# A change to a kernel

A Trainium2 kernel in raw Bass for eight cores. Each change is traced through the code before it is run; then its result is given, and at the end why.

## The inputs

From the reference program:

~~~python
D_MODEL = 1024
BATCH = 8
SEQ = 2048
DEPTH = 1
D_MIX = D_MODEL
FOX_HEADS = 8
FOX_HEAD_DIM = 64
FOX_WIDTH = FOX_HEADS * FOX_HEAD_DIM
MLSTM_HEADS = 4
MLSTM_HEAD_DIM = 128
MLSTM_WIDTH = MLSTM_HEADS * MLSTM_HEAD_DIM
MLSTM_CONV = 4
MLSTM_CHUNK = 64
Q_BLOCK = 128
IN_COLS = 3 * FOX_WIDTH + FOX_HEADS + 3 * MLSTM_WIDTH + 2 * MLSTM_HEADS + MLSTM_WIDTH
D_FF = 2816
FFN_CONV = 3
N_MOD = 6
EPS = 1e-6
def setup_inputs(seed: int = 0) -> dict:
    key = jax.random.key(seed)
    ks = jax.random.split(key, 24)
    f32 = jnp.float32
    nrm = lambda k, shape: jax.random.normal(k, shape, f32)
    x = nrm(ks[0], (BATCH, SEQ, D_MODEL))
    c = nrm(ks[1], (BATCH, D_MODEL))
    w_ada = nrm(ks[2], (DEPTH, D_MODEL, N_MOD * D_MODEL)) * (0.5 * D_MODEL ** -0.5)
    b_ada = 0.02 * nrm(ks[3], (DEPTH, N_MOD * D_MODEL))
    g_pre_mix = 1.0 + 0.05 * nrm(ks[4], (DEPTH, D_MODEL))
    g_post_mix = 1.0 + 0.05 * nrm(ks[5], (DEPTH, D_MODEL))
    w_in = nrm(ks[6], (DEPTH, D_MODEL, IN_COLS)) * D_MODEL ** -0.5
    b_gate = jnp.concatenate([
        3.0 + 0.5 * nrm(ks[7], (DEPTH, FOX_HEADS)),
        0.1 * nrm(ks[8], (DEPTH, MLSTM_HEADS)),
        3.0 + 0.5 * nrm(ks[9], (DEPTH, MLSTM_HEADS))],
        axis=-1)
    mlstm_conv_w = nrm(ks[10], (DEPTH, MLSTM_CONV, 2 * MLSTM_WIDTH)) * MLSTM_CONV ** -0.5
    mlstm_conv_b = 0.02 * nrm(ks[11], (DEPTH, 2 * MLSTM_WIDTH))
    g_mlstm_head = 1.0 + 0.05 * nrm(ks[12], (DEPTH, MLSTM_WIDTH))
    w_out = nrm(ks[13], (DEPTH, D_MIX, D_MODEL)) * D_MIX ** -0.5
    g_pre_ffn = 1.0 + 0.05 * nrm(ks[14], (DEPTH, D_MODEL))
    g_post_ffn = 1.0 + 0.05 * nrm(ks[15], (DEPTH, D_MODEL))
    w_up = nrm(ks[16], (DEPTH, D_MODEL, 2 * D_FF)) * D_MODEL ** -0.5
    ffn_conv_w = nrm(ks[17], (DEPTH, FFN_CONV, 2 * D_FF)) * FFN_CONV ** -0.5
    ffn_conv_b = 0.02 * nrm(ks[18], (DEPTH, 2 * D_FF))
    w_down = nrm(ks[19], (DEPTH, D_FF, D_MODEL)) * D_FF ** -0.5
    return {"x": x, "c": c, "w_ada": w_ada, "b_ada": b_ada, "g_pre_mix": g_pre_mix,
            "g_post_mix": g_post_mix, "w_in": w_in, "b_gate": b_gate, "mlstm_conv_w": mlstm_conv_w,
            "mlstm_conv_b": mlstm_conv_b, "g_mlstm_head": g_mlstm_head, "w_out": w_out,
            "g_pre_ffn": g_pre_ffn, "g_post_ffn": g_post_ffn, "w_up": w_up, "ffn_conv_w": ffn_conv_w,
            "ffn_conv_b": ffn_conv_b, "w_down": w_down}
~~~

## The kernel

This version passes the check below. Parts that the changes do not touch are left out, as marked.

~~~python
import math
from contextlib import ExitStack
import numpy as np
import concourse.bass as bass
import concourse.mybir as mybir
from concourse.bass_utils import run_bass_kernel_spmd
F32 = mybir.dt.float32
BF16 = mybir.dt.bfloat16
AF = mybir.ActivationFunctionType
ALU = mybir.AluOpType
NCORES = 8
SEQ = 2048
DM = 1024
DFF = 2816
EPS = 1e-6
# ... lines 16 to 22 left out
C_MCW = 88
C_MCB = 120
C_GMH = 128
C_FCW = 132
# ... lines 27 to 29 left out
def build_nc(debug_taps=False):
# ... lines 31 to 37 left out
    d_wout = nc.dram_tensor("wout", [8 * 128, 1024], F32, kind="ExternalInput").ap()
# ... lines 39 to 49 left out
    with ExitStack() as st:
        def sem(name):
            return st.enter_context(nc.semaphore(name))
        def sbt(stack, name, F, dt):
            return stack.enter_context(nc.sbuf_tensor("sb_" + name, [128, F], dt))
        def AP(t, F, off, dims, p0=0, npart=128):
            return bass.AP(t, p0 * F + off, [[F, npart]] + [list(d) for d in dims])
        PSALL = st.enter_context(nc.psum_tensor("ps", [128, 4096], F32))
        PS = [PSALL[:, i * 512:(i + 1) * 512] for i in range(8)]
# ... lines 59 to 67 left out
        AR = sbt(st, "AR", 8 * 2048, BF16)
# ... lines 69 to 73 left out
        ident_b = cb[:, 0:128]
# ... lines 75 to 114 left out
        with ExitStack() as phB:
# ... lines 116 to 131 left out
            with ExitStack() as ph:
# ... lines 133 to 156 left out
                s_vps = sem("pe_v")
# ... lines 158 to 231 left out
                def pe_proj(blk, s):
                    bank = pe_bank(12 * blk + s)
                    if s < 8:
# ... lines 235 to 237 left out
                        for kc in range(8):
                            if s == 0:
                                pe.wait_ge(s_h, 8 * blk + kc + 1)
                            i = pe.matmul(bank, W[ch][:, kc * 128:(kc + 1) * 128], hblk(kc, blk),
                                          start=(kc == 0), stop=(kc == 7))
                        i.then_inc(s_kps if s % 2 == 0 else s_qps, 1)
                    else:
# ... lines 245 to 247 left out
                        for kc in range(8):
                            i = pe.matmul(bank, BIGA[:, kc * 2048 + tt * 128: kc * 2048 + (tt + 1) * 128],
# ... lines 250 to 260 left out
                def pe_f():
# ... lines 262 to 288 left out
                    for idx in range(len(items) + LA):
                        if idx < len(items):
# ... lines 291 to 300 left out
                            if diag:
                                i = pe.matmul(PS[idx % 4][:, 0:128], ident_b, trineg_b, start=False, stop=True)
# ... lines 303 to 321 left out
                def act_square(blk):
# ... lines 323 to 325 left out
                    act.activation(SQ[:, 0:4096], XB[blk % 2], AF.Square).then_inc(s_sq, 1)
                def act_rstd(blk):
# ... lines 328 to 332 left out
                    act.activation(RSTD[:, 0:512], RSTD[:, 0:512], AF.Exp, scale=-0.5).then_inc(s_rstd, 1)
                def act_q(blk, ch):
                    bank = PS[(12 * blk + 2 * ch + 1) % 4]
                    act.wait_ge(s_qps, 4 * blk + ch + 1)
                    for hh in range(2):
                        hq = 2 * ch + hh
                        act.activation(QZ[hh * 64:(hh + 1) * 64, hq * 2048 + blk * 512: hq * 2048 + (blk + 1) * 512],
                                       bank[hh * 64:(hh + 1) * 64, :], AF.Identity, scale=0.125).then_inc(s_qz, 1)
                def act_f():
# ... lines 342 to 347 left out
                    for blk in range(4):
                        if blk < 3:
                            act_square(blk + 1)
                        else:
                            act.wait_ge(s_g, 2)
                            act.activation(SPc[:, 0:256], GX[:, 0:256], AF.Exp, scale=-1.0).then_inc(s_ga, 1)
# ... lines 354 to 360 left out
                        for tt in range(blk * 4, blk * 4 + 4):
                            act.wait_ge(s_vps, tt + 1)
                            act.activation(AP(VA, 16384, tt * 1024, [[256, 4], [1, 64]]),
                                           AP(PSALL, 4096, (tt % 4) * 512, [[128, 4], [1, 64]]), AF.Copy).then_inc(s_va, 1)
# ... lines 365 to 372 left out
                def dve_xn(blk, c):
                    dve.wait_ge(s_rstd, blk + 1)
                    xs = XB[blk % 2][:, c * 512:(c + 1) * 512]
                    dve.tensor_tensor(xs, xs, RSTD[:, 0:512], ALU.mult).then_inc(s_xn, 1)
                def dve_h(blk, c):
                    dve.wait_ge(s_xn, blk * 8 + c + 1)
                    dve.tensor_scalar(hblk(c, blk), XB[blk % 2][:, c * 512:(c + 1) * 512], der[:, c:c + 1], modT[:, c:c + 1],
                                      ALU.mult, ALU.add).then_inc(s_h, 1)
# ... lines 381 to 389 left out
                def dve_vcopy(tt):
                    dve.wait_ge(s_va, tt + 1)
                    dve.tensor_copy(AP(VA, 16384, tt * 1024 + 128 + 64, [[256, 4], [1, 64]]),
                                    AP(PSALL, 4096, (tt % 4) * 512 + 64, [[128, 4], [1, 64]])).then_inc(s_vd, 1)
                def dve_gates1():
# ... lines 395 to 397 left out
                    dve.tensor_tensor(AP(GX, 256, 0, [[16, 16], [1, 16]]), AP(GT, 256, 0, [[16, 16], [1, 16]]),
                                      AP(smalls, NSM, C_BG, [[0, 16], [1, 16]]), ALU.add).then_inc(s_g, 1)
                    dve.memset(OFFS[:, 0:16], 0.0).then_inc(s_g, 1)
                def dve_gates2():
                    dve.wait_ge(s_gcum, 1)
                    for j in range(16):
                        dve.wait_ge(s_g, 3 + j)
                        dve.tensor_tensor(OFFS[:, (j + 1) * 16:(j + 2) * 16], PS[7][:, j * 16:(j + 1) * 16],
                                          OFFS[:, j * 16:(j + 1) * 16], ALU.add).then_inc(s_g, 1)
                    dve.wait_ge(s_g, 19)
                    dve.tensor_tensor(AP(MID, 128, 0, [[16, 8], [1, 16]]), AP(OFFS, 272, 0, [[32, 8], [1, 16]]),
                                      AP(OFFS, 272, 32, [[32, 8], [1, 16]]), ALU.add).then_inc(s_g, 1)
                    dve.tensor_tensor(CS[:, 0:256], PS[6][:, 0:256], OFFS[:, 0:256], ALU.add).then_inc(s_g, 1)
                    dve.wait_ge(s_g, 20)
                    dve.tensor_scalar(MID[:, 0:128], MID[:, 0:128], 0.5, None, ALU.mult).then_inc(s_g, 1)
                def dve_gates3():
                    dve.wait_ge(s_g, 22)
                    for j in range(16):
                        dve.tensor_tensor(AP(BIASF, 1024, j * 64, [[8, 8], [1, 8]]),
                                          AP(CS, 256, j * 16, [[0, 8], [1, 8]]),
                                          AP(MID, 128, 0, [[16, 8], [1, 8]]), ALU.subtract).then_inc(s_g, 1)
                def dve_gates4():
                    dve.tensor_tensor(AP(AI, 64, 0, [[4, 16], [1, 4]]), AP(CS, 256, 12, [[16, 16], [1, 4]]),
                                      AP(GX, 256, 8, [[16, 16], [1, 4]]), ALU.add).then_inc(s_g, 1)
                def dve_f():
                    dve.wait_ge(s_small, 16)
                    for s in range(16):
# ... lines 425 to 429 left out
                        if s == 8:
                            dve.wait_ge(s_mod, 8)
                            dve.scalar_tensor_tensor(der[:, 0:8], modT[:, 8:16], 1.0, smalls[:, C_GPM:C_GPM + 8],
                                                     ALU.add, ALU.mult).then_inc(s_der, 1)
# ... lines 434 to 464 left out
                    for idx in range(len(items) + LA):
                        if idx >= LA:
                            h, qb, j = items[idx - LA]
                            c, p0, rd, bn = h // 2, (h % 2) * 64, qb % 2, h * 8 + qb
                            if j == 2 * qb + 1:
# ... lines 470 to 473 left out
                                dve.tensor_tensor(OT[p0:p0 + 64, c * 2048 + qb * 256: c * 2048 + (qb + 1) * 256],
                                                  PS[4 + rd][p0:p0 + 64, 0:256], RD[rd][p0:p0 + 64, 0:256],
                                                  ALU.mult).then_inc(s_on, 1)
# ... lines 477 to 479 left out
                    dve.tensor_tensor(der[:, 8:16], modT[:, 16:24], smalls[:, C_GOM:C_GOM + 8], ALU.mult).then_inc(s_der2, 1)
                    dve.scalar_tensor_tensor(der[:, 16:24], modT[:, 32:40], 1.0, smalls[:, C_GPF:C_GPF + 8],
                                             ALU.add, ALU.mult).then_inc(s_der2, 1)
                    dve.tensor_tensor(der[:, 24:32], modT[:, 40:48], smalls[:, C_GOF:C_GOF + 8], ALU.mult).then_inc(s_der2, 1)
# ... lines 484 to 489 left out
            WOR = sbt(phB, "WOR", 8192, BF16)
            WO = WOR
            WORF = WOR[:].bitcast(F32)
            s_wo = [sem(f"dma_wo{m}") for m in range(8)]
# ... lines 494 to 496 left out
            with ExitStack() as ph:
                QKm = AR
                ACM = [WORF[:, i * 1024:(i + 1) * 1024] for i in range(3)]
                SIG = [WORF[:, 3072 + i * 512: 3584 + i * 512] for i in range(2)]
                TAILS = sbt(ph, "tails", 8 * 3, F32)
                GMB = sbt(ph, "gmb", 512, F32)
                GP = sbt(ph, "GP", 8 * 512, BF16)
                V = [sbt(ph, f"Vm{i}", 516, BF16) for i in range(3)]
                WK = [sbt(ph, f"WK{i}", 512, F32) for i in range(2)]
                P = [sbt(ph, f"Pm{i}", 512, BF16) for i in range(2)]
                KT = [sbt(ph, f"KT{i}", 512, BF16) for i in range(2)]
                VW = [sbt(ph, f"VW{i}", 516, BF16) for i in range(2)]
                SQ4 = [sbt(ph, f"SQ4_{i}", 516, F32) for i in range(2)]
                Y = [sbt(ph, f"Ym{i}", 512, BF16) for i in range(2)]
                CT = sbt(ph, "CT", 516, F32)
                CD = sbt(ph, "CDm", 516, F32)
                CB = [sbt(ph, f"CBm{i}", 516, BF16) for i in range(2)]
                A0 = sbt(ph, "A0", 129, F32)
                RWP = [sbt(ph, f"RWP{i}", 100, F32) for i in range(2)]
                RW = RWP[0][:, 32:100]
                MB = sbt(ph, "MB", 68, F32)
                GARG = sbt(ph, "GARG", 256, F32)
                GE = sbt(ph, "GE", 256, F32)
                SSQ = sbt(ph, "SSQ", 64, F32)
                E2 = sbt(ph, "E2m", 64, F32)
                RR = sbt(ph, "RRm", 64, F32)
                WG, DECAY, FLOOR, WGN = 0, 64, 128, 192
                s_cinit = sem("pool_c_init")
                s_gmb = sem("dma_gmb")
                s_macc = sem("act_mconv")
                s_mtap = sem("dve_mtaps")
                s_qk = sem("act_qk")
                s_mops = sem("pe_o_tile")
                s_sig = sem("act_tanh_o")
                s_sg = sem("pool_sigmoid")
# ... lines 532 to 535 left out
                s_wk = sem("pool_wk")
                s_sp = sem("pe_s")
                s_p = sem("dve_pm")
                s_ktp = sem("pe_kt")
                s_kt = sem("act_kt")
                s_mvp = sem("pe_v_tile")
                s_mv = sem("act_v")
                s_vw = sem("pool_vw")
                s_pv = sem("pe_pv")
                s_dl = sem("pe_delta")
                s_cd = sem("pool_cdec")
                s_ct = sem("dve_ct")
                s_cb2 = sem("act_cb")
                s_sqm = sem("act_sqm")
                s_ssq = sem("dve_ssq")
                s_e2 = sem("dve_e2")
                s_tt = sem("dve_tt")
                s_rr = sem("act_rr")
                s_ym = sem("dve_ym")
                s_ytp = sem("pe_yt")
                s_ot = sem("act_ot")
                def tapcum(n):
                    return 3 * min(n, 8) + 6 * max(0, n - 8)
                def bc4(t, F, c, inner):
# ... lines 560 to 571 stand in the diff
                    pool.memset(CT[:], 0.0).then_inc(s_cinit, 1)
                    pool.memset(CB[1][:], 0.0).then_inc(s_cinit, 1)
                    pool.memset(kcol[:, 3:4], math.log(EPS)).then_inc(s_cinit, 1)
                    for i in range(2):
                        pool.memset(RWP[i][0:1, 0:36], 0.0).then_inc(s_cinit, 1)
                    for i in range(3):
                        pool.memset(AP(V[i], 516, 128, [[129, 4], [1, 1]]), 1.0).then_inc(s_cinit, 1)
                    for half in range(2):
                        for i in range(8):
                            n = half * 8 + i
# ... lines 582 to 587 left out
                            pool.tensor_scalar(sg, sg, 0.5, 0.5, ALU.mult, ALU.add).then_inc(s_sg, 1)
                            pool.wait_ge(s_sg, n + 1)
                            if half == 1:
                                pool.wait_ge(s_ym, 4 * (i + 1))
                            pool.tensor_tensor(GP[:, i * 512:(i + 1) * 512], sg, GMB[:], ALU.mult).then_inc(s_gp, 1)
                        if half == 0:
                            pool.wait_ge(s_gca, 4)
                            pool.wait_ge(s_cinit, 8)
# ... lines 596 to 619 stand in the diff
                    pool.tensor_tensor(h4(WK[c % 2][:]), AP(cf, 512, 128, [[0, 4], [1, 128]]), bc4(GE, 256, WG + c * 4, 128),
                                       ALU.mult).then_inc(s_wk, 1)
                def sp_m():
                    sp.dma_start(out=GMB[:], in_=bass.AP(d_gmh, 0, [[0, 128], [1, 512]])).then_inc(s_gmb, 16)
                    for v, (src, c0) in enumerate([(der, 8), (der, 16), (modT, 24), (der, 24)]):
                        sp.dma_start(out=bass.AP(d_bc, v * 1024, [[1, 128], [128, 8]]), in_=src[:, c0:c0 + 8],
                                     allow_slow_non_contiguous=True).then_inc(s_bcw, 16)
                    sp.wait_ge(s_bcw, 64)
                    for v in range(4):
                        sp.dma_start(out=BC[v][:], in_=bass.AP(d_bc, v * 1024, [[0, 128], [1, 1024]])).then_inc(s_bc, 16)
                def pe_qk(n):
                    half, p = n // 8, n % 2
# ... lines 632 to 634 left out
                    if n == 8:
                        pe.wait_ge(s_mv, 8)
                        pe.wait_ge(s_p, 8)
                    if n == 9:
                        pe.wait_ge(s_kt, 8)
                        pe.wait_ge(s_ot, 8)
                    for b2 in range(2):
                        for kc in range(8):
                            i = pe.matmul(PS[2 * p + b2], WM[n % 4][:, kc * 128:(kc + 1) * 128], hblk(kc, 2 * half + b2),
                                          start=(kc == 0), stop=(kc == 7))
                    i.then_inc(s_mps, 1)
                def pe_o(t):
# ... lines 647 to 650 left out
                    if t == 8:
                        pe.wait_ge(s_ym, 4 * 8)
# ... lines 653 to 656 left out
                def pe_v(t):
                    if t:
                        pe.wait_ge(s_mv, t)
                    for kc in range(8):
                        i = pe.matmul(PS[0], BIGA[:, kc * 2048 + t * 128: kc * 2048 + (t + 1) * 128],
                                      WTM[:, kc * 1024: kc * 1024 + 512], start=(kc == 0), stop=(kc == 7))
                    i.then_inc(s_mvp, 1)
                def pe_yt(c):
                    pe.wait_ge(s_ym, 4 * (c + 1))
                    if c:
                        pe.wait_ge(s_ot, c)
                    for h in range(4):
                        i = pe.matmul(PS[3].bitcast(BF16)[:, h * 128:(h + 1) * 128], Y[c % 2][:, h * 128:(h + 1) * 128], ident_b,
                                      is_transpose=True)
                    i.then_inc(s_ytp, 1)
                def pe_m():
                    for half in range(2):
                        c0 = half * 8
                        for i8 in range(8):
                            pe_qk(c0 + i8)
                            if half == 1 and i8 == 0:
                                pe_yt(7)
                            if half == 0 or i8 >= 1:
                                pe_o(c0 + i8 - (1 if half else 0))
                            if half == 0 and i8 == 0:
                                pe.matmul(PS[7][0:64, 0:128], AI[:, 0:64], ident_f, is_transpose=True).then_inc(s_gcp, 1)
                            if half == 0 and i8 == 2:
# ... lines 684 to 686 left out
                            if half == 0 and i8 == 4:
                                pe.wait_ge(s_gcd, 7)
                                pe.matmul(PS[7][:, 192:260], ones_f[0:1, :], RW[0:1, 0:68], start=True, stop=True).then_inc(s_gcp, 1)
                        if half == 1:
                            pe_o(15)
                        pe.wait_ge(s_qk, 8 * (half + 1))
                        pe.wait_ge(s_sig, 8 * (half + 1))
# ... lines 694 to 729 stand in the diff
                            if c < 15:
                                pe.wait_ge(s_kt, c + 1)
                                pe.wait_ge(s_vw, c + 1)
# ... lines 733 to 744 stand in the diff
                    if n >= 3:
                        act.wait_ge(s_qk, n - 2)
                    if n < 8:
                        act.activation(TAILS[:, ch * 3:(ch + 1) * 3], PSALL[:, 1024 * p + 1021: 1024 * p + 1024], AF.Copy)
                    act.activation(ACM[n % 3], PSALL[:, 1024 * p: 1024 * (p + 1)], AF.Identity,
                                   bias=smalls[:, C_MCB + ch: C_MCB + ch + 1],
                                   scale=smalls[:, C_MCW + ch * 4 + 3: C_MCW + ch * 4 + 4]).then_inc(s_macc, 1)
                def act_silu(n):
                    half, ch = n // 8, n % 8
                    act.wait_ge(s_mtap, tapcum(n + 1))
                    act.activation(QKm[:, ch * 2048 + half * 1024: ch * 2048 + (half + 1) * 1024], ACM[n % 3],
                                   AF.Silu).then_inc(s_qk, 1)
                def act_tanh(t):
# ... lines 758 to 760 left out
                    act.activation(SIG[t % 2], PS[4 + t % 2], AF.Tanh, scale=0.5).then_inc(s_sig, 1)
                def act_v(c):
                    act.wait_ge(s_mvp, c + 1)
                    if c >= 3:
                        act.wait_ge(s_dl, c - 2)
                    act.activation(AP(V[c % 3], 516, 0, [[129, 4], [1, 128]]), h4(PS[0]), AF.Copy).then_inc(s_mv, 1)
                def act_cb(c):
                    act.wait_ge(s_ct, c + 1)
                    act.activation(CB[c % 2][:], CT[:], AF.Copy).then_inc(s_cb2, 1)
                def act_sq(c):
# ... lines 771 to 777 stand in the diff
                    act.wait_ge(s_rr, 2 * c + 1)
                    act.activation(RR[:, c * 4:(c + 1) * 4], RR[:, c * 4:(c + 1) * 4], AF.Exp, scale=-0.5).then_inc(s_rr, 1)
                def act_ot(c):
                    act.wait_ge(s_ytp, c + 1)
                    act.activation(AP(OT, 16384, 4 * 2048 + c * 128, [[2048, 4], [1, 128]]),
                                   h4(PS[3].bitcast(BF16)[:, 0:512]), AF.Copy).then_inc(s_ot, 1)
                def act_m():
                    for half in range(2):
                        c0 = half * 8
                        for i8 in range(8):
                            act_conv(c0 + i8)
                            if half == 1 and i8 == 0:
                                act_ot(7)
                            if half == 0 or i8 >= 1:
                                act_tanh(c0 + i8 - (1 if half else 0))
                            if i8:
                                act_silu(c0 + i8 - 1)
                        if half == 1:
                            act_tanh(15)
                        act_silu(c0 + 7)
                        if half == 0:
                            act.wait_ge(s_gcd, 13)
                            act.activation(GE[:, 0:64], GARG[:, 0:64], AF.Exp, bias=kcol[:, 1:2]).then_inc(s_gca, 1)
                            act.activation(GE[:, 64:128], GARG[:, 64:128], AF.Exp).then_inc(s_gca, 1)
# ... lines 802 to 826 stand in the diff
                    acc, base = ACM[n % 3], 1024 * p
                    for k in range(1, 4):
                        wcol = smalls[:, C_MCW + ch * 4 + 3 - k: C_MCW + ch * 4 + 4 - k]
                        if k > 1:
                            dve.wait_ge(s_mtap, tapcum(n) + (k - 1) * (2 if half else 1))
                        dve.scalar_tensor_tensor(acc[:, k:1024], PSALL[:, base: base + 1024 - k], wcol, acc[:, k:1024],
                                                 ALU.mult, ALU.add).then_inc(s_mtap, 1)
                        if half:
                            dve.scalar_tensor_tensor(acc[:, 0:k], TAILS[:, ch * 3 + 3 - k: ch * 3 + 3], wcol, acc[:, 0:k],
                                                     ALU.mult, ALU.add).then_inc(s_mtap, 1)
                def dve_g_a():
# ... lines 838 to 840 left out
                    dve.tensor_reduce(A0[0:64, 128:129], A0[0:64, 0:128], mybir.AxisListType.X, ALU.max).then_inc(s_gcd, 1)
                def dve_g_b():
                    dve.wait_ge(s_gcp, 2)
                    dve.wait_ge(s_cinit, 8)
# ... lines 845 to 850 left out
                def dve_g_c():
                    dve.wait_ge(s_gcp, 3)
                    dve.tensor_copy(MB[:], PS[7][:, 192:260]).then_inc(s_gcd, 1)
                    dve.wait_ge(s_gcd, 8)
                    dve.tensor_tensor(GARG[:, 0:64], AI[:, 0:64], MB[:, 4:68], ALU.subtract).then_inc(s_gcd, 1)
                    dve.tensor_tensor(GARG[:, 64:128], MB[:, 0:64], MB[:, 4:68], ALU.subtract).then_inc(s_gcd, 1)
                    dve.tensor_tensor(GARG[:, 128:192].rearrange("p (c h) -> p c h", h=4),
                                      AP(CS, 256, 12, [[16, 16], [1, 4]]), AP(MB, 68, 4, [[4, 16], [1, 4]]),
                                      ALU.subtract).then_inc(s_gcd, 1)
                    dve.wait_ge(s_gcd, 11)
                    dve.tensor_scalar(GARG[:, 128:192], GARG[:, 128:192], 50.0, None, ALU.min).then_inc(s_gcd, 1)
                    dve.tensor_tensor(GARG[:, 192:252], AI[:, 0:60], MB[:, 8:68], ALU.subtract).then_inc(s_gcd, 1)
                def dve_norm_m(c):
                    c4 = slice(c * 4, (c + 1) * 4)
                    sq = h129(SQ4[c % 2][:])
                    dve.wait_ge(s_sqm, c + 1)
                    dve.tensor_reduce(SSQ[:, c4], sq[:, :, 0:128], mybir.AxisListType.X, ALU.add).then_inc(s_ssq, 1)
                    dve.scalar_tensor_tensor(E2[:, c4], AP(SQ4[c % 2], 516, 128, [[129, 4]]), 128.0 * EPS,
                                             GE[:, FLOOR + c * 4: FLOOR + c * 4 + 4], ALU.mult, ALU.max).then_inc(s_e2, 1)
                    dve.wait_ge(s_ssq, c + 1)
                    dve.wait_ge(s_e2, c + 1)
                    dve.tensor_tensor(RR[:, c4], SSQ[:, c4], E2[:, c4], ALU.add).then_inc(s_tt, 1)
# ... lines 873 to 887 stand in the diff
                def dve_m():
                    for half in range(2):
                        c0 = half * 8
                        for i8 in range(8):
                            dve_taps(c0 + i8)
                            if half == 0:
                                if i8 == 0:
                                    dve_g_a()
                                if i8 == 2:
# ... lines 897 to 913 stand in the diff
                pe_m()
                act_m()
                dve_m()
                end_stage()
            ARF = AR[:].bitcast(F32)
            W = [AR[:, i * 1024:(i + 1) * 1024] for i in range(4)]
# ... lines 920 to 929 left out
            with ExitStack() as ph:
# ... lines 931 to 954 left out
                def pool_c():
# ... lines 956 to 958 left out
                    for t in range(0, 16, 2):
# ... lines 960 to 962 left out
                        pool.tensor_tensor(HB[t % 3][:], H0[t % 2][:], BC[2][:], ALU.add).then_inc(s_hbp, 1)
# ... lines 964 to 976 left out
                def pe_htrans(t):
# ... lines 978 to 983 left out
                    for c in range(8):
                        ii = pe.matmul(PS[6 + t % 2].bitcast(BF16)[:, c * 128:(c + 1) * 128], HB[t % 3][:, c * 128:(c + 1) * 128],
                                       ident_b, is_transpose=True)
                    ii.then_inc(s_tp, 1)
                def pe_c():
                    for t in range(16 + 3):
                        if t < 16:
                            if t >= 3:
                                pe.wait_ge(s_xm, t - 2)
                            for kc in range(8):
                                if t == 0:
                                    pe.wait_ge(s_wo[kc], 16)
                                for hf in range(2):
                                    ii = pe.matmul(PS[2 * (t % 3) + hf], OT[:, kc * 2048 + t * 128: kc * 2048 + (t + 1) * 128],
                                                   WO[:, kc * 1024 + hf * 512: kc * 1024 + (hf + 1) * 512],
# ... lines 999 to 1002 left out
                def act_c():
                    for t in range(16 + 3):
                        if t < 16:
                            act.wait_ge(s_ops, t + 1)
                            act.activation(JK[:], PSALL[:, 1024 * (t % 3): 1024 * (t % 3 + 1)], AF.Square, scale=1.0 / 32,
# ... lines 1008 to 1011 left out
                            act.activation(SS[:, 32 + t: 33 + t], SS[:, 32 + t: 33 + t], AF.Exp, scale=-0.5).then_inc(s_rs1, 1)
                        if 1 <= t < 17:
                            act.wait_ge(s_x1, t)
                            act.activation(JK[:], X1[(t - 1) % 3][:], AF.Square, scale=1.0 / 32,
# ... lines 1016 to 1019 left out
                            act.activation(SS[:, 47 + t: 48 + t], SS[:, 47 + t: 48 + t], AF.Exp, scale=-0.5).then_inc(s_rs2, 1)
                        if t >= 3:
                            act.wait_ge(s_tp, t - 2)
                            act.activation(AP(BIGA, 16384, (t - 3) * 128, [[2048, 8], [1, 128]]),
                                           PS[6 + (t - 3) % 2].bitcast(BF16), AF.Copy).then_inc(s_ht, 1)
                def dve_c():
                    for t in range(16 + 1):
                        if t < 16:
# ... lines 1028 to 1032 left out
                            dve.scalar_tensor_tensor(X1[t % 3][:], PSALL[:, 1024 * (t % 3): 1024 * (t % 3 + 1)],
                                                     SS[:, 32 + t: 33 + t], BC[0][:], ALU.mult, ALU.mult).then_inc(s_xm, 1)
                            dve.wait_ge(s_xm, t + 1)
                            dve.wait_ge(s_xt[t % 4], 16 * (t // 4 + 1))
                            dve.tensor_tensor(X1[t % 3][:], X1[t % 3][:], XT[t % 4][:], ALU.add).then_inc(s_x1, 1)
                        if t >= 1:
# ... lines 1039 to 1042 left out
                            dve.scalar_tensor_tensor(H0[u % 2][:], X1[u % 3][:], SS[:, 48 + u: 49 + u], BC[1][:], ALU.mult,
                                                     ALU.mult).then_inc(s_h0, 1)
                            if u % 2 == 1:
# ... lines 1046 to 1048 left out
                                dve.tensor_tensor(HB[u % 3][:], H0[u % 2][:], BC[2][:], ALU.add).then_inc(s_hbd, 1)
# ... lines 1050 to 1054 left out
        with ExitStack() as ph:
# ... lines 1056 to 1058 left out
            with ExitStack() as ph2:
# ... lines 1060 to 1063 left out
                def pool_u():
# ... lines 1065 to 1070 left out
                    for i in range(22):
# ... lines 1072 to 1080 left out
                        pool.tensor_tensor(G[:, i * 2048:(i + 1) * 2048], ACC[(2 * i) % 3][:, 0:2048],
                                           ACC[(2 * i + 1) % 3][:, 0:2048], ALU.mult).then_inc(s_gg, 1)
# ... lines 1083 to 1095 left out
                def act_acc(w, hf):
# ... lines 1097 to 1100 left out
                    act.activation(ACC[w % 3][:, hf * 1024:(hf + 1) * 1024], PSALL[:, o + hf * 1024: o + (hf + 1) * 1024],
                                   AF.Identity, bias=smalls[:, C_FCB + ch: C_FCB + ch + 1],
                                   scale=smalls[:, C_FCW + ch * 3 + 2: C_FCW + ch * 3 + 3]).then_inc(s_acc, 1)
# ... lines 1104 to 1112 left out
                def dve_u():
                    for w in range(44):
                        ch, o = up_chunk(w), 2048 * (w % 2)
                        for hf in range(2):
                            dve.wait_ge(s_acc, 2 * w + hf + 1)
                            for tap in (1, 0):
# ... lines 1119 to 1122 left out
                                dve.scalar_tensor_tensor(
                                    ACC[w % 3][:, lo:hi], PSALL[:, o + lo - sh: o + hi - sh],
                                    smalls[:, C_FCW + ch * 3 + tap: C_FCW + ch * 3 + tap + 1], ACC[w % 3][:, lo:hi],
                                    ALU.mult, ALU.add).then_inc(s_tap, 1)
# ... lines 1127 to 1130 left out
            with ExitStack() as ph2:
                BIGF = BIGA[:].bitcast(F32)
                XT = [BIGF[:, i * 1024:(i + 1) * 1024] for i in range(3)]
                Y = [BIGF[:, (3 + i) * 1024:(4 + i) * 1024] for i in range(2)]
# ... lines 1135 to 1144 left out
                def sp_store(t):
                    sp.wait_ge(s_xo, t + 1)
                    sp.dma_start(out=d_out[t * 128:(t + 1) * 128, :], in_=Y[t % 2]).then_inc(s_out[t % 2], 16)
# ... lines 1148 to 1263 left out
~~~

## The check

Each version is built for the chip and then run in the instruction-level simulator with its race detector on. The run must end, and the outputs must be finite and agree with the reference within bounds. A version can fail by a data race, a semaphore race, a deadlock, NaN or inf, wrong values, a read of memory that it has not written, or a refusal by the build. The simulator fills memory that was never written with NaN and refuses most reads of bytes that still belong to an earlier tile. The race detector takes semaphore waits and drains, with what follows from them, as order. Queue order serves between TensorE's matmuls and transposes, except in the row-tile case below; on another engine it does not order a compute instruction's write after an earlier compute instruction's read, whatever the distance. It also counts as data races, when nothing orders them, two engines on one PSUM bank and 32-partition quadrant, reads included; two matmuls from different row tiles of one tiling mode into one bank and quadrant; and two Pool instructions in which different Q7 cores both read or both write the same 16 partitions, the cores being counted from each operand's start partition. A wait on an engine's compute instruction covers its earlier compute instructions. Most reads of SBUF or PSUM bytes last written under another tensor's name are refused, padding included.

## Change 1, to the kernel above

~~~diff
--- before.py
+++ after.py
@@ -560,12 +560,14 @@
                     return AP(t, F, c, [[1, 4], [0, inner]])
                 def h129(ap):
                     return ap.rearrange("p (h l) -> p h l", h=4)
-                def num_ap(off, n):
-                    return AP(PSALL, 4096, 4 * 512 + off, [[512, 2], [129, 2], [1, n]])
-                def pairs(ap, n):
-                    return ap.rearrange("p (b h l) -> p b h l", b=2, h=2)[:, :, :, 0:n]
-                def hcol(bank, h):
-                    return PS[bank + h // 2][:, (h % 2) * 129:(h % 2) * 129 + 129]
+                def num_ap(c):
+                    return AP(PSALL, 4096, (4 + 2 * (c % 2)) * 512, [[512, 2], [129, 2], [1, 129]])
+                def pairs(ap):
+                    return ap.rearrange("p (b h l) -> p b h l", b=2, h=2)
+                def ncol(c, h):
+                    return PS[4 + 2 * (c % 2) + h // 2][:, (h % 2) * 129:(h % 2) * 129 + 129]
+                def dcol(h):
+                    return PS[4 + h][:, 258:387]
                 def h4(ap):
                     return ap.rearrange("p (h l) -> p h l", h=4)
                 def pool_m():
@@ -596,24 +598,32 @@
                         else:
                             pool.wait_ge(s_qk, 16)
                             pool.wait_ge(s_gp, 16)
-                            for m in range(8):
-                                pool.dma_start(out=WO[:, m * 1024:(m + 1) * 1024],
-                                               in_=d_wout[m * 128:(m + 1) * 128, :]).then_inc(s_wo[m], 16)
-                        for c in range(half * 8, half * 8 + 8):
-                            if c == 0:
-                                pool_wk(0)
-                            if c < 15:
-                                pool_wk(c + 1)
-                                if c:
-                                    pool.wait_ge(s_ct, c)
-                                    pool.wait_ge(s_cb2, c)
-                                pool.tensor_tensor(h129(CD[:]), h129(CT[:]), bc4(GE, 256, DECAY + (c + 1) * 4, 129),
-                                                   ALU.mult).then_inc(s_cd, 1)
-                                pool.wait_ge(s_mv, c + 1)
-                                if c >= 2:
-                                    pool.wait_ge(s_dl, c - 1)
-                                pool.tensor_tensor(h129(VW[c % 2][:]), h129(V[c % 3][:]), bc4(GE, 256, WGN + c * 4, 129),
-                                                   ALU.mult).then_inc(s_vw, 1)
+                        c0 = half * 8
+                        pool_wk(c0)
+                        pool_vw(c0)
+                        pool_cd(c0)
+                        pool_wk(c0 + 1)
+                        for c in range(c0, c0 + 8):
+                            if c + 1 < min(15, c0 + 8):
+                                pool_vw(c + 1)
+                                pool_cd(c + 1)
+                            if c + 2 < c0 + 8:
+                                pool_wk(c + 2)
+                            if half == 1 and c - c0 < 4:
+                                for m in range(2 * (c - c0), 2 * (c - c0) + 2):
+                                    pool.dma_start(out=WO[:, m * 1024:(m + 1) * 1024],
+                                                   in_=d_wout[m * 128:(m + 1) * 128, :]).then_inc(s_wo[m], 16)
+                def pool_cd(c):
+                    if c:
+                        pool.wait_ge(s_ct, c)
+                    pool.tensor_tensor(h129(CD[:]), h129(CT[:]), bc4(GE, 256, DECAY + (c + 1) * 4, 129),
+                                       ALU.mult).then_inc(s_cd, 1)
+                def pool_vw(c):
+                    pool.wait_ge(s_mv, c + 1)
+                    if c >= 2:
+                        pool.wait_ge(s_dl, c - 1)
+                    pool.tensor_tensor(h129(VW[c % 2][:]), h129(V[c % 3][:]), bc4(GE, 256, WGN + c * 4, 129),
+                                       ALU.mult).then_inc(s_vw, 1)
                 def pool_wk(c):
                     if c >= 2:
                         pool.wait_ge(s_p, c - 1)
@@ -694,36 +704,23 @@
                         if half == 0:
                             pe.wait_ge(s_gcd, 13)
                         pe_v(c0)
+                        pe_s(c0)
+                        pe_kt(c0)
+                        pe_v(c0 + 1)
                         for c in range(c0, c0 + 8):
-                            if c:
-                                pe.wait_ge(s_p, c)
-                            for h in range(4):
-                                i = pe.matmul(PS[1][:, h * 128:(h + 1) * 128],
-                                              QKm[:, (4 + h) * 2048 + c * 128: (4 + h) * 2048 + (c + 1) * 128],
-                                              QKm[:, h * 2048 + c * 128: h * 2048 + (c + 1) * 128], start=True, stop=True)
-                            i.then_inc(s_sp, 1)
-                            if c:
-                                pe.wait_ge(s_kt, c)
-                            for h in range(4):
-                                i = pe.matmul(PS[2].bitcast(BF16)[:, h * 128:(h + 1) * 128],
-                                              QKm[:, (4 + h) * 2048 + c * 128: (4 + h) * 2048 + (c + 1) * 128], ident_b,
-                                              is_transpose=True)
-                            i.then_inc(s_ktp, 1)
-                            if c + 1 < c0 + 8:
-                                pe_v(c + 1)
                             pe.wait_ge(s_p, c + 1)
                             pe.wait_ge(s_mv, c + 1)
-                            if c:
-                                pe.wait_ge(s_ym, 4 * c)
+                            if c >= 2:
+                                pe.wait_ge(s_ym, 4 * (c - 1))
                             for h in range(4):
-                                pe.matmul(hcol(4, h), P[c % 2][:, h * 128:(h + 1) * 128], V[c % 3][:, h * 129:(h + 1) * 129],
+                                pe.matmul(ncol(c, h), P[c % 2][:, h * 128:(h + 1) * 128], V[c % 3][:, h * 129:(h + 1) * 129],
                                           start=True, stop=False, skip_group_check=True)
                                 if h == 0:
                                     if c:
                                         pe.wait_ge(s_cb2, c)
                                     else:
                                         pe.wait_ge(s_cinit, 8)
-                                i = pe.matmul(hcol(4, h), QKm[:, h * 2048 + c * 128: h * 2048 + (c + 1) * 128],
+                                i = pe.matmul(ncol(c, h), QKm[:, h * 2048 + c * 128: h * 2048 + (c + 1) * 128],
                                               CB[(c + 1) % 2][:, h * 129:(h + 1) * 129], start=False, stop=True,
                                               skip_group_check=True)
                             i.then_inc(s_pv, 1)
@@ -733,12 +730,35 @@
                                 if c:
                                     pe.wait_ge(s_ct, c)
                                 for h in range(4):
-                                    i = pe.matmul(hcol(6, h), KT[c % 2][:, h * 128:(h + 1) * 128],
-                                                  VW[c % 2][:, h * 129:(h + 1) * 129], start=True, stop=True)
+                                    i = pe.matmul(dcol(h), KT[c % 2][:, h * 128:(h + 1) * 128],
+                                                  VW[c % 2][:, h * 129:(h + 1) * 129], start=True, stop=True,
+                                                  skip_group_check=True)
                                 i.then_inc(s_dl, 1)
-                            if c > c0:
-                                pe_yt(c - 1)
+                            if c + 1 < c0 + 8:
+                                pe_s(c + 1)
+                                pe_kt(c + 1)
+                            if c - 2 >= c0:
+                                pe_yt(c - 2)
+                            if c + 2 < c0 + 8:
+                                pe_v(c + 2)
+                        pe_yt(c0 + 6)
                     pe_yt(15)
+                def pe_s(c):
+                    if c:
+                        pe.wait_ge(s_p, c)
+                    for h in range(4):
+                        i = pe.matmul(PS[1][:, h * 128:(h + 1) * 128],
+                                      QKm[:, (4 + h) * 2048 + c * 128: (4 + h) * 2048 + (c + 1) * 128],
+                                      QKm[:, h * 2048 + c * 128: h * 2048 + (c + 1) * 128], start=True, stop=True)
+                    i.then_inc(s_sp, 1)
+                def pe_kt(c):
+                    if c:
+                        pe.wait_ge(s_kt, c)
+                    for h in range(4):
+                        i = pe.matmul(PS[2].bitcast(BF16)[:, h * 128:(h + 1) * 128],
+                                      QKm[:, (4 + h) * 2048 + c * 128: (4 + h) * 2048 + (c + 1) * 128], ident_b,
+                                      is_transpose=True)
+                    i.then_inc(s_ktp, 1)
                 def act_conv(n):
                     p, ch = n % 2, n % 8
                     act.wait_ge(s_mps, n + 1)
@@ -771,7 +791,7 @@
                     act.wait_ge(s_pv, c + 1)
                     if c >= 2:
                         act.wait_ge(s_tt, c - 1)
-                    act.activation(pairs(SQ4[c % 2][:], 129), num_ap(0, 129), AF.Square, scale=128.0 ** -0.5).then_inc(s_sqm, 1)
+                    act.activation(pairs(SQ4[c % 2][:]), num_ap(c), AF.Square, scale=128.0 ** -0.5).then_inc(s_sqm, 1)
                 def act_r(c):
                     act.wait_ge(s_tt, c + 1)
                     act.activation(RR[:, c * 4:(c + 1) * 4], RR[:, c * 4:(c + 1) * 4], AF.Ln).then_inc(s_rr, 1)
@@ -802,25 +822,28 @@
                             act.activation(GE[:, 128:192], GARG[:, 128:192], AF.Exp, bias=kcol[:, 3:4], scale=2.0).then_inc(s_gca, 1)
                             act.activation(GE[:, 192:252], GARG[:, 192:252], AF.Exp, bias=kcol[:, 1:2]).then_inc(s_gca, 1)
                         act_v(c0)
+                        act_kt(c0)
+                        act_v(c0 + 1)
                         for c in range(c0, c0 + 8):
                             if c > c0:
-                                act_cb(c - 1)
-                            act.wait_ge(s_ktp, c + 1)
-                            if c >= 2:
-                                act.wait_ge(s_dl, c - 1)
-                            act.activation(KT[c % 2][:], PS[2].bitcast(BF16)[:, 0:512], AF.Copy).then_inc(s_kt, 1)
-                            if c > c0:
                                 act_r(c - 1)
+                            act_sq(c)
+                            if c < 15:
+                                act_cb(c)
                             if c + 1 < c0 + 8:
-                                act_v(c + 1)
-                            if c >= c0 + 2:
+                                act_kt(c + 1)
+                            if c - 2 >= c0:
                                 act_ot(c - 2)
-                            act_sq(c)
-                        if half == 0:
-                            act_cb(c0 + 7)
+                            if c + 2 < c0 + 8:
+                                act_v(c + 2)
                         act_r(c0 + 7)
                         act_ot(c0 + 6)
                     act_ot(15)
+                def act_kt(c):
+                    act.wait_ge(s_ktp, c + 1)
+                    if c >= 2:
+                        act.wait_ge(s_dl, c - 1)
+                    act.activation(KT[c % 2][:], PS[2].bitcast(BF16)[:, 0:512], AF.Copy).then_inc(s_kt, 1)
                 def dve_taps(n):
                     half, p, ch = n // 8, n % 2, n % 8
                     dve.wait_ge(s_macc, n + 1)
@@ -873,15 +896,23 @@
                 def dve_state(c):
                     dve.wait_ge(s_dl, c + 1)
                     dve.wait_ge(s_cd, c + 1)
-                    dve.tensor_tensor(CT[:].rearrange("p (b l) -> p b l", b=2), CD[:].rearrange("p (b l) -> p b l", b=2),
-                                      AP(PSALL, 4096, 6 * 512, [[512, 2], [1, 258]]), ALU.add).then_inc(s_ct, 1)
+                    if c:
+                        dve.wait_ge(s_cb2, c)
+                    dve.tensor_tensor(h129(CT[:]), h129(CD[:]), AP(PSALL, 4096, 4 * 512 + 258, [[512, 4], [1, 129]]),
+                                      ALU.add).then_inc(s_ct, 1)
+                def dve_p(c):
+                    dve.wait_ge(s_sp, c + 1)
+                    dve.wait_ge(s_wk, c + 1)
+                    if c >= 2:
+                        dve.wait_ge(s_pv, c - 1)
+                    dve.tensor_tensor(P[c % 2][:], PS[1], WK[c % 2][:], ALU.mult).then_inc(s_p, 1)
                 def dve_y(c):
                     dve.wait_ge(s_rr, 2 * (c + 1))
                     dve.wait_ge(s_gp, 8 * (c // 8 + 1))
                     if c >= 2:
                         dve.wait_ge(s_ytp, c - 1)
                     for h in range(4):
-                        dve.scalar_tensor_tensor(Y[c % 2][:, h * 128:(h + 1) * 128], hcol(4, h)[:, 0:128],
+                        dve.scalar_tensor_tensor(Y[c % 2][:, h * 128:(h + 1) * 128], ncol(c, h)[:, 0:128],
                                                  RR[:, c * 4 + h: c * 4 + h + 1],
                                                  GP[:, (c % 8) * 512 + h * 128: (c % 8) * 512 + (h + 1) * 128],
                                                  ALU.mult, ALU.mult).then_inc(s_ym, 1)
@@ -897,17 +928,15 @@
                                     dve_g_b()
                                 if i8 == 4:
                                     dve_g_c()
+                        dve_p(c0)
                         for c in range(c0, c0 + 8):
-                            if c > c0:
-                                dve_state(c - 1)
-                            dve.wait_ge(s_sp, c + 1)
-                            dve.wait_ge(s_wk, c + 1)
-                            dve.tensor_tensor(P[c % 2][:], PS[1], WK[c % 2][:], ALU.mult).then_inc(s_p, 1)
+                            if c < 15:
+                                dve_state(c)
+                            if c + 1 < c0 + 8:
+                                dve_p(c + 1)
                             if c > c0:
                                 dve_y(c - 1)
                             dve_norm_m(c)
-                        if half == 0:
-                            dve_state(c0 + 7)
                         dve_y(c0 + 7)
                 pool_m()
                 sp_m()
~~~

### Trace

1. Hunks, in diff order.
 - Helpers: `num_ap(c)` and `ncol(c, h)` put numerators in banks 4,5 (even c) or 6,7 (odd c), columns 0..257. `dcol(h)` puts delta head h in bank 4+h, columns 258..386.
 - Pool: `pool_cd` and `pool_vw` are split out and, with `pool_wk`, run ahead. The `s_cb2` wait leaves the CD write, and the WO loads spread over c = 8..11.
 - PE: `pe_s`, `pe_kt` and `pe_v` run ahead. Pv waits `s_ym` at 4*(c-1). Delta goes to `dcol`. `pe_yt` lags by two.
 - ACT: `act_sq` uses `num_ap(c)`; `act_cb(c)` and `act_kt(c+1)` follow `act_sq(c)`.
 - DVE: `dve_state` reads four banks and waits `s_cb2` at c; `dve_p` is split out; state(c) runs in trip c.

2. Helper shapes. `ncol(c, 1)` ends at column 258 and `dcol` covers 258..386, below 512, so no element is shared. `num_ap(1)` starts at 6*512 and steps 512, giving banks 6 and 7. The state operand `[[512, 4], [1, 129]]` from 4*512+258 hits exactly the four `dcol` ranges. Its one PSUM input is the delta; CD is in SBUF. The operands are legal. Every bank 4..7 now holds both a numerator and a delta, however, so bank order must be checked apart from bytes.

3. Pool counts. Half 0 issues wk(0), vw(0), cd(0), wk(1); trip 0 issues vw(1), cd(1), wk(2); trip 6 issues vw(7), cd(7); trip 7 issues nothing. Half 1 starts wk(8), vw(8), cd(8), wk(9), and trip 13 issues vw(14), cd(14) as the last. So `s_wk` reaches 16, and `s_vw` and `s_cd` reach 15, matching the `c < 15` consumers. cd(8) waits `s_ct` at 8, which state(7) gives in half 0 without needing cd(8). Nothing is stuck here.

4. CD and CT reuse. cd(c) waits `s_ct` at c, so state(c-1) has read CD. state(c) waits `s_cd` at c+1, so cd(c) has read CT before CT is overwritten, and `if c: dve.wait_ge(s_cb2, c)` covers `act_cb(c-1)`'s read of CT. The removed Pool wait has thus been moved to the writer that needs it. For c = 0 CT comes from the memset, which Pool's wait for `s_cinit` at 8 covers before cd(0).

5. Does the order across queues close a cycle? Trip 0:
 - PE: v(0), s(0), kt(0), v(1) after `s_mv` 1, pv(0) after `s_p` 1 and `s_mv` 1, dl(0) after `s_kt` 1 and `s_vw` 1, s(1), kt(1), v(2) after `s_mv` 2.
 - ACT: v(0), kt(0), v(1), sq(0), cb(0) after `s_ct` 1, kt(1), v(2).
 - DVE: p(0), state(0) after `s_dl` 1, p(1), norm(0).

 Each wait is met by something earlier. Trip 5: pv(5) needs `s_ym` 16, which is y(3), issued in DVE trip 4 after state(4) and p(5). y(3) needs r(3), in ACT trip 4, and r(3) needs norm(3), in DVE trip 3. No cycle. Trip 15 skips dl, state and cb. `pe_yt(14)` and `pe_yt(15)` follow, with `act_ot(14)` and `act_ot(15)` in the same order. No deadlock is visible.

6. Buffers run ahead. `act_v(c+2)` overwrites V[(c-1)%3] after `s_dl` at c, meaning dl(c-1), which follows pv(c-1) on PE and vw(c-1) through `s_vw`. KT and VW are held by `s_dl` at c-1. `act_cb(c)` waits `s_ct` at c+1, which follows dl(c) and therefore pv(c), the last reader of that CB slot's older neighbour. `dve_p(c)` waits `s_pv` at c-1. These orders hold.

7. Do delta writes disturb accumulation? Per the Trainium skill's PSUM page, a first matmul clears the written-bits of its whole bank on the quadrants it writes. In pv, each head's pair is issued back to back, h = 0 then h = 1 in one bank, and dl(c) begins only after pv(c)'s last matmul. pv(c+1)'s clearing touches bits only, and finished deltas are never accumulated onto. The values survive.

8. DVE numerator reads against PE. Within a half y(c-1) is behind state(c), which waits `s_dl` at c+1, so dl(c) is finished. pv(c+1), the next PE writer to that parity, waits `s_ym` at 4c, so y(c-1) is finished first, and dl(c+1) follows on the queue. In between, within a half, PE touches only banks 0..3. The PE and DVE pairs are ordered.

9. ACT numerator reads against PE: is `act_sq(c)` separated from dl(c)? `act_sq(0)` waits `act.wait_ge(s_pv, c + 1)`, that is 1, then reads banks 4 and 5. `s_pv` rises at pv(0)'s last matmul, and PE goes on to dl(0), whose waits are `s_kt` 1, `s_vw` 1 and, for c > 0, `s_ct` c.
 - `s_kt` 1 comes from act_kt(0), issued before act_sq(0), so it does not cover the read.
 - `s_vw` 1 comes from Pool after `s_mv` 1.
 - Nothing in dl(0) waits on `s_sqm`, and act_sq has no `s_dl` wait.

 `dcol(0)` and `dcol(1)` write banks 4 and 5 on all partitions while ACT reads banks 4 and 5. Columns 0..257 and 258..386 are disjoint, yet the Trainium skill's PSUM page states that a different address in the same bank and quadrant still collides. For odd c, `dcol(2)` and `dcol(3)` meet `num_ap` in banks 6 and 7 likewise.

10. Could a transitive order rescue it? For c = 1, dl(1) adds `s_ct` 1, state(0), which waits `s_dl` 1, `s_cd` 1; again no `s_sqm`. The earlier layout kept deltas in banks 6 and 7, away from numerators in 4 and 5, so it needed no such wait.

11. A second pair: state(0) on DVE reads banks 4..7 after `s_dl` 1, while act_sq(0) may still read banks 4 and 5. DVE's `s_sqm` wait is in `dve_norm_m`, after state(c) in the trip. Reads against reads count too, so this is a second unordered bank pair.

12. Remaining places. `pe_o(8)` waits `s_ym` 32, behind state(7) and sq(7). pv(8) follows `s_sig` 16, so the tanh reads of banks 4 and 5 are done. WO loads follow `s_qk` 16 and `s_gp` 16, after the last ACM and SIG uses. These are clean.

13. Weighing: deadlock, counts and values hold. The unordered PE delta write and ACT square read share banks 4 and 5 at c = 0, on the printed lines and on every schedule as far as ordering goes; the DVE state read adds another. The forecast is a data race of the PSUM-bank kind, first at act_sq(0) against dl(0).

Verdict before the run: it fails with a data race (chance of passing: 4 in 100).

### Result

The version failed with a data race.

~~~text
PsumBankConflict: PSUM bank conflict (core 0): Activation READ(ps) and the earlier PE WRITE(ps) both use PSUM bank 4, partitions 0-31, and nothing orders them: the earlier instruction is PE instruction #2438 and engine Activation is only synchronized with PE instructions through #2437.
Prior Instruction I-6184 :  PE Matmult out=[dt.float32@ps_set+2306:[[4096, 128], [1, 129]]] in=[dt.bfloat16@sb_VW0_set:[[516, 128], [1, 129]], dt.bfloat16@sb_KT0_set:[[512, 128], [1, 128]]] start_tensor_calc=True stop_tensor_calc=True tile_size=(128, 128) tile_position=(0, 0) 
Current Instruction I-7138 : ACT Activation out=[dt.float32@sb_SQ4_0_set:[[516, 128], [1, 516]]] in=[dt.float32@ps_set+2048:[[4096, 128], [512, 2], [1, 258]], 0, 0.08838834764831845, 0] func=ActivationFunctionType.Square  update:S[act_sqm]++1
~~~

## Trying a fix

Step 9 of the trace already found this fault. The prior PE matmul I-6184 is `dcol(0)` of dl(0), at 2306 = 4*512 + 258. The Activation I-7138 is `act_sq(0)`, from 2048. `s_pv` covers PE only through #2437. A PE wait on `s_sqm` before the deltas also cures step 11.

~~~diff
--- before.py
+++ after.py
@@ -728,4 +728,5 @@
                                 pe.wait_ge(s_kt, c + 1)
                                 pe.wait_ge(s_vw, c + 1)
+                                pe.wait_ge(s_sqm, c + 1)
                                 if c:
                                     pe.wait_ge(s_ct, c)
~~~

dl(c) now follows `act_sq(c)`, and state(c), behind `s_dl` at c+1, follows it too. Of the reads in the other direction, state(c-1) precedes p(c), pv(c) and sq(c). The new wait could close a cycle only if sq(c) needed dl(c): it needs pv(c), norm(c-2) and, through `act_r(c-1)`, norm(c-1), all of which come without it. Counts and space are unchanged. What remains is a fault hidden behind the first, in left-out lines or a later trip. Chance of passing: 88 in 100.

The patched version passed the check.

The pass confirms that holding dl(c) until `act_sq(c)` has read clears the report, and no second fault showed; the patched version was not run on a chip. The patch cures the fault. It gives up the overlap of the deltas with the square, also for the two heads whose banks `act_sq(c)` does not read. For odd c the wait could stand before head 2 alone, since heads 0 and 1 write banks 4 and 5. `s_dl` rises at head 3, still behind that wait, so step 11's pair would stay ordered. For even c heads 0 and 1 are the sharing ones and come first, so there the wait already stands at the right place for this issue order.

## Why change 1 failed

The deciding rule, from the Trainium skill's PSUM page: two engines on one bank and 32-partition quadrant need an order, even at disjoint columns. Before the change `hcol(4, h)` kept the numerators in banks 4 and 5 and `hcol(6, h)` the deltas in banks 6 and 7, so neither the delta matmuls nor the state read met the square's banks.

Results on a chip could be wrong too: that page reports PSUM_COLLISION and wrong reads on trn2 when accesses overlap; this kernel on a chip is not run.

The trace in hindsight. Step 9 decided it, naming the `act_sq` read against `dcol(0)` in bank 4 and the missing `s_sqm` wait; steps 10 and 13 carried it on.

Step 2 says `ncol(c, 1)` "ends at column 258"; its last column is 129 + 129 - 1 = 257. The conclusion that no element is shared holds.

The second pair of step 11, state reads against `act_sq`, is real in the printed code but was not reported. The patched version orders it as well: `dve_state(c)` waits for dl(c), which now waits for `act_sq(c)`.

The patched version ran to its end with right values and one PE wait more before each dl(c) than the failing version. That agrees with step 5, no cycle across the queues, and with step 7, bits cleared without harm to the values.

To carry over. When PSUM regions are repacked so that another engine's operand shares a bank, check order by bank and quadrant, not by column: any two accesses by different engines to one bank and 32-partition quadrant, reads against reads included, must be ordered, directly or through other waits.
